# A change to a kernel

A Trainium2 kernel in Tile for eight cores. Each change is traced through the code before it is run; then its result is given, and at the end why.

## The inputs

From the reference program:

~~~python
D_MODEL = 1024
BATCH = 1
SEQ = 256
DEPTH = 2
D_MIX = D_MODEL
CONV_CH = D_MIX // 2
SGU_CH = D_MIX - CONV_CH
CONV_GROUPS = 8
SGU_HEADS = 4
SGU_HEAD_DIM = SGU_CH // SGU_HEADS
CONV_WIDTH = 31
CHUNK = 128
D_IN = 2 * CONV_CH + 2 * SGU_CH
D_FF = 2816
N_EXPERTS = 8
TOP_K = 2
N_DENSE = (DEPTH + 1) // 2
N_MOE = DEPTH // 2
EPS = 1e-6
kernel_name = "hybrid_conv_gmlp_moe_block"
_drawn_inputs = setup_float32
def setup_float32(seed: int = 0) -> dict:
    key = jax.random.key(0)
    ks = jax.random.split(key, 24)
    nrm = lambda k, shp, s: jax.random.normal(k, shp, jnp.float32) * s
    L = DEPTH
    return {
        "x": nrm(ks[0], (BATCH, SEQ, D_MODEL), 1.0),
        "norm_mix": 1.0 + nrm(ks[1], (L, D_MODEL), 0.05),
        "w_in": nrm(ks[2], (L, D_MODEL, D_IN), D_MODEL ** -0.5),
        "conv_w": nrm(ks[3], (L, CONV_WIDTH, 1, CONV_CH), CONV_WIDTH ** -0.5),
        "conv_b": nrm(ks[4], (L, CONV_CH), 0.02),
        "conv_ng": 1.0 + nrm(ks[5], (L, CONV_CH), 0.05),
        "conv_nb": nrm(ks[6], (L, CONV_CH), 0.02),
        "sgu_ng": 1.0 + nrm(ks[7], (L, SGU_CH), 0.05),
        "sgu_nb": nrm(ks[8], (L, SGU_CH), 0.02),
        "sgu_w": nrm(ks[9], (L, SGU_HEADS, CHUNK, CHUNK), CHUNK ** -0.5),
        "sgu_b": 1.0 + nrm(ks[10], (L, SGU_HEADS, CHUNK), 0.1),
        "w_out": nrm(ks[11], (L, D_MIX, D_MODEL), D_MIX ** -0.5),
        "norm_ffn": 1.0 + nrm(ks[12], (L, D_MODEL), 0.05),
        "ffn_wg": nrm(ks[13], (N_DENSE, D_MODEL, D_FF), D_MODEL ** -0.5),
        "ffn_wu": nrm(ks[14], (N_DENSE, D_MODEL, D_FF), D_MODEL ** -0.5),
        "ffn_wd": nrm(ks[15], (N_DENSE, D_FF, D_MODEL), D_FF ** -0.5),
        "moe_router": nrm(ks[16], (N_MOE, D_MODEL, N_EXPERTS), D_MODEL ** -0.5),
        "moe_wg": nrm(ks[17], (N_MOE, N_EXPERTS, D_MODEL, D_FF), D_MODEL ** -0.5),
        "moe_wu": nrm(ks[18], (N_MOE, N_EXPERTS, D_MODEL, D_FF), D_MODEL ** -0.5),
        "moe_wd": nrm(ks[19], (N_MOE, N_EXPERTS, D_FF, D_MODEL), D_FF ** -0.5),
        "norm_final": 1.0 + nrm(ks[20], (D_MODEL,), 0.05),
    }
def setup_float32(seed=0):
    import zlib
    import numpy as np
    out = dict(_drawn_inputs(seed))
    spreads = {}
    factors = {'conv_nb': 3.632, 'sgu_nb': 3.929}
    for name, (base, spread) in spreads.items():
        noise = np.random.default_rng([zlib.crc32(name.encode()), seed]).standard_normal(out[name].shape)
        drawn = base * np.exp(spread * noise) if base else spread * noise
        out[name] = __import__('jax').numpy.asarray(drawn.astype(out[name].dtype))
    for name, factor in factors.items():
        out[name] = (out[name] * factor).astype(out[name].dtype)
    return out
def setup_inputs():
    return {k: jnp.asarray(v).astype(jnp.bfloat16) for k, v in setup_float32(0).items()}
~~~

## The kernel

This version passes the check below. Parts that the changes do not touch are left out, as marked.

~~~python
import numpy as np
import concourse.bass as bass
from concourse import mybir
from concourse.masks import make_identity, make_upper_triangular
BF = mybir.dt.bfloat16
F32 = mybir.dt.float32
I32 = mybir.dt.int32
U32 = mybir.dt.uint32
AF = mybir.ActivationFunctionType
OP = mybir.AluOpType
G = [list(range(8))]
EPS = 1e-6
def input_shard_spec():
    c = ("core_a", "core_b", "hbm")
    p = ("core_a", "core_b")
    return {
        "conv_w": (None, None, None, c),
        "conv_b": (None, c),
        "conv_ng": (None, c),
        "conv_nb": (None, c),
        "sgu_ng": (None, c),
        "sgu_nb": (None, c),
# ... lines 23 to 31 left out
def kernel(tc, ins, outs):
    nc = tc.nc
    E = mybir.EngineType
    with tc.manual_schedule(engines={E.PE, E.Activation, E.DVE, E.SP}):
        _body(tc, ins, outs)
def _body(tc, ins, outs):
    nc = tc.nc
    ET = mybir.EngineType
    sy, ac, ve, pe, gp = nc.sync, nc.scalar, nc.vector, nc.tensor, nc.gpsimd
    with tc.sbuf_pool(name="const", bufs=1) as cp, tc.sbuf_pool(name="wk", bufs=1) as wk, \
            tc.sbuf_pool(name="wt", bufs=1) as wt, tc.psum_pool(name="ps", bufs=4) as pp, tc.psum_pool(name="pg", bufs=1) as gpool:
        def ps(dt=F32):
            n = 512 if dt == F32 else 1024
            return pp.tile([128, n], dt, name="b")
        gbk = [gpool.tile([128, 512], F32, name=f"g{j}") for j in range(4)]
        gps = [gbk[j // 2][:, (j % 2) * 256:(j % 2) * 256 + 256] for j in range(8)]
        xin = wk.tile([128, 2, 1024], BF, name="xin", tag="A")
# ... lines 49 to 54 left out
        def gate(d, after):
            tc.add_manual_dep(d.ins, after.ins.name, mybir.DependencyInfo(mybir.DependencyClass.Sync, mybir.DependencyReason.DATA), reason="pace")
        def load_win(l, after=None, v=None):
            src = ins["w_in"][l].rearrange("(k p) e -> p k e", p=128)
            if not v:
                win.append(wt.tile([128, 8, 320], BF, name=f"win{l}", tag="win"))
            w = win[l]
            parts = ((128, pid * 64 + 512, 64), (0, pid * 64, 64), (64, pid * 64 + 1024, 64), (192, (pid // 2) * 128 + 1536, 128))
            for lo, col, m in parts if v is None else parts[3:] if v else parts[:3]:
                d = sy.dma_start(out=w[:, :, lo:lo + m], in_=src[:, :, bass.ds(col, m)])
                if after is not None:
                    gate(d, after)
                    after = None
        def load_wou(l, after=None):
            wo = wt.tile([128, 1024], BF, name=f"wou{l}", tag="wou")
            wou.append(wo)
            d = sy.dma_start(out=wo[0:64, :], in_=ins["w_out"][l][bass.ds(pid * 64, 64), :])
            if after is not None:
                gate(d, after)
            sy.dma_start(out=wo[64:128, :], in_=ins["w_out"][l][bass.ds(pid * 64 + 512, 64), :])
        load_win(0)
        pv = wk.tile([64, 128], BF, name="pv", tag="nsq")
        ve.memset(pv[:], 0.0)
        pw = wk.tile([64, 128], BF, name="pw", tag="nh0")
        ve.memset(pw[:], 0.0)
        pw1 = wk.tile([4, 128], BF, name="pw1", tag="nh1")
        ve.memset(pw1[:], 0.0)
        dmy = cp.tile([128, 8], F32, name="dmy")
        ve.memset(dmy[:], 1.0)
        epst = cp.tile([128, 1], F32, name="epst")
        ve.memset(epst[:], EPS)
        cwv = ins["conv_w"][:].rearrange("l j o c -> l j (o c)")
        pn = wk.tile([16, 128], BF, name="pn", tag="mcs")
        ac.dma_start(out=pn[:], in_=ins["norm_mix"][:].rearrange("l (k p) -> (l k) p", p=128))
        ac.activation(dmy[:, 0:1], dmy[:, 1:2], AF.Abs_reciprocal_sqrt)
        ac.dma_start(out=pv[32:63, 0:64], in_=cwv[0])
        ac.dma_start(out=pv[32:47, 64:128], in_=cwv[0, 16:31])
        snb = wk.tile([128, 2, 64], BF, name="snb")
        cbr = cp.tile([128, 128], BF, name="cbr")
        ve.memset(cbr[:], 0.0)
        ac.dma_start(out=cbr[0:1, :], in_=ins["conv_b"][:].rearrange("(o l) d -> o (l d)", o=1))
        sgw = wk.tile([128, 2, 128], BF, name="sgw")
        sgb = wk.tile([1, 2, 128], BF, name="sgb")
        xow = [wk.tile([32, 512], BF, name=f"xow{x}", tag=f"pay{x}") for x in range(2)]
        rtr = wk.tile([8, 128, 8], BF, name="rtr", tag="ag1A")
        wg0 = wt.tile([128, 8, 352], BF, name="wg0", tag="wg0")
        wu0 = wt.tile([128, 8, 352], BF, name="wu0", tag="wu0")
        wd0 = wt.tile([128, 3, 1024], BF, name="wd0", tag="wd0")
# ... lines 103 to 106 left out
        def half(w, src, h):
            sy.dma_start(out=w[:, 4 * h:4 * h + 4], in_=src[512 * h:512 * h + 512].rearrange("(k p) f -> p k f", p=128))
        def xown(x):
            sy.dma_start(out=xow[x][:], in_=ins["x"][0][bass.ds(pid * 32, 32), x * 512:(x + 1) * 512])
# ... lines 111 to 127 left out
        for e in range(2):
            mwg.append(wt.tile([128, 8, 1408], BF, name=f"mwg{e}"))
            mwu.append(wt.tile([128, 8, 1408], BF, name=f"mwu{e}"))
        for q in range(4):
            mwd[0].append(wt.tile([128, 3, 1024], BF, name=f"mwd0_{q}"))
        idn = cp.tile([128, 128], BF, name="idn")
        make_identity(nc, idn[:])
        one = cp.tile([128, 128], BF, name="one")
        gp.memset(one[:], 1.0)
        idf = cp.tile([128, 128], F32, name="idf")
        make_identity(nc, idf[:])
        onef = cp.tile([128, 128], F32, name="onef")
        gp.memset(onef[:], 1.0)
        cpad = wk.tile([128, 286], BF, name="cpad")
        gp.memset(cpad[:], 0.0)
        cen = cp.tile([128, 64], F32, name="cen")
# ... lines 144 to 147 left out
        nhalf = cp.tile([128, 2], F32, name="nhalf")
        gp.memset(nhalf[:], -0.5)
        om = cp.tile([128, 128], BF, name="om")
        gp.memset(om[:], 1.0 / 1024)
        upi = cp.tile([128, 128], BF, name="upi")
        make_upper_triangular(nc, upi[:], 1.0, diag=True)
        ups = cp.tile([128, 128], BF, name="ups")
        make_upper_triangular(nc, ups[:], 1.0, diag=False)
        iot = cp.tile([128, 256], BF, name="iot")
        gp.iota(iot[:], pattern=[[1, 256]], base=0, channel_multiplier=0, allow_small_or_imprecise_dtypes=True)
        io8 = cp.tile([32, 8], F32, name="io8")
        gp.iota(io8[:], pattern=[[1, 8]], base=0, channel_multiplier=0, allow_small_or_imprecise_dtypes=True)
        cnti = cp.tile([1, 4], I32, name="cnti")
        def table(f):
            ac.activation(dmy[:, 0:1], dmy[:, 1:2], f)
        def warm(n, bank=0):
            for _ in range(n):
                pe.matmul(gps[bank].rearrange("p (a b) -> p a b", a=2), lhsT=idn[:],
                          rhs=idn[:].unsqueeze(1).broadcast_to([128, 2, 128]), start=True, stop=True)
# ... lines 167 to 180 left out
        def feed(t, after=None):
            first = True
            while moe_q and t >= 0.2:
# ... lines 184 to 199 left out
                if isinstance(dst, tuple):
                    e, q, c = dst
                    if e == 1 and q // 3 >= len(mwd[1]):
                        mwd[1].append(wt.tile([128, 3, 1024], BF, name=f"mwd1_{q // 3}", tag=("wg0", "wu0", "wd0", "mwd1_3")[q // 3]))
# ... lines 204 to 208 left out
        def evac(i, out, in_):
            if i % 2 == 0:
                return ve.tensor_copy(out, in_)
            return ac.copy(out, in_)
        HALF = ((0, 4), (4, 8))
        THIRD = ((0, 4), (4, 6), (6, 8))
        def a2a(send, name, cuts=HALF):
            tg = {"a": "recv0", "c": "recv1", "e": "recv0", "z": "recv1"}[name]
            recv = [wk.tile([128, 8, 32 * (k1 - k0)], BF, name=f"recv{name}{x}", tag=f"{tg}{x}") for x, (k0, k1) in zip("ABC", cuts)]
            n = len(cuts)
            with tc.collective(replica_groups=G, shared_outs=[r[:] for r in recv], sems=n, stream=name) as cc:
                inc = [cc.remote_dma_broadcast_einops(recv[x][:], send[x][:], remote_sem=cc.sems[x], rearrange="R p S f -> S p R f") for x in range(n)]
                for x in range(n):
                    cc.wait_inc(cc.sems[x], inc[x], acquire=[recv[x][:]])
            return recv
        def allgather(mine, name, kmajor=False):
            tg = {"b": "ag0", "d": "ag1"}[name]
            al = [wk.tile([128, 8, 128], BF, name=f"ag{name}{x}", tag=f"{tg}{x}") for x in "AB"]
            with tc.collective(replica_groups=G, shared_outs=[r[:] for r in al], sems=2, stream=name) as cc:
# ... lines 228 to 234 left out
                for x in range(2):
                    cc.wait_inc(cc.sems[x], inc[x], acquire=[al[x][:]])
            return al
        def residual(xold):
            p = [ps(), ps()]
            for x in range(2):
                pe.matmul(p[x][:, 0:128], lhsT=idf[:], rhs=xold[:, x * 128:(x + 1) * 128], start=True, stop=False)
            return p
        def add_parts(recv, p, g, name, cuts=HALF, dt=F32):
            sq = wk.tile([128, 256], BF, name="sq" + name, tag="nsq")
            xg = wk.tile([128, 8, 32], dt, name="xg" + name, tag="nxg")
            for (k0, k1), r in zip(cuts, recv):
                x, c0 = k0 // 4, 32 * (k0 % 4)
                for s in range(8):
                    pe.matmul(p[x][:, c0:c0 + 32 * (k1 - k0)], lhsT=idn[:], rhs=r[:, s, :], start=False, stop=(s == 7 and k1 % 4 == 0))
                if k1 % 4 == 0:
                    ac.activation(sq[:, x * 128:(x + 1) * 128], p[x][:, 0:128], AF.Square)
                    ve.tensor_tensor(out=xg[:, 4 * x:4 * x + 4, :], in0=p[x][:, 0:128].rearrange("p (k t) -> p k t", t=32),
                                     in1=g[:, 4 * x:4 * x + 4].unsqueeze(2).broadcast_to([128, 4, 32]), op=OP.mult)
            return sq, xg
        def saver(p, name):
            def save():
                xn = wk.tile([128, 256], F32, name="x" + name, tag="xn" + str(int(name) % 2))
                for x in range(2):
                    ve.tensor_copy(xn[:, x * 128:(x + 1) * 128], p[x][:, 0:128])
                return xn
            return save
        def sum_norm(recv, p, g, name):
            pm = ps()
            sq, xg = add_parts(recv, p, g, name)
            for k in range(8):
                pe.matmul(pm[:, 0:32], lhsT=om[:], rhs=sq[:, k * 32:(k + 1) * 32], start=(k == 0), stop=(k == 7))
            rs = wk.tile([128, 32], F32, name="rs" + name, tag="nrs")
            ac.activation(rs[:], pm[:, 0:32], AF.Abs_reciprocal_sqrt, bias=epst[:])
            h = [wk.tile([128, 128], BF, name=f"h{name}{x}", tag=f"nh{x}") for x in range(2)]
            for x in range(2):
                last[0] = ve.tensor_tensor(out=h[x][:].rearrange("p (k t) -> p k t", t=32), in0=xg[:, 4 * x:4 * x + 4, :],
                                           in1=rs[:].unsqueeze(1).broadcast_to([128, 4, 32]), op=OP.mult)
            return saver(p, name), h
        def rstd_tok(sq, pm, name):
            for k in range(8):
                pe.matmul(pm[0:32, 0:1], lhsT=sq[:, k * 32:(k + 1) * 32], rhs=om[:, 0:1], start=(k == 0), stop=(k == 7))
            rs = wk.tile([32, 1], F32, name="rt" + name, tag="nrs")
            ac.activation(rs[:], pm[0:32, 0:1], AF.Abs_reciprocal_sqrt, bias=epst[0:32, :])
            return rs
        last = [None]
        def send_tile(name, cuts=HALF):
            send = [wk.tile([128, 8, 32 * (k1 - k0)], BF, name=f"send{name}{x}", tag=f"send{x}") for x, (k0, k1) in enumerate(cuts)]
            return send, [t[:].rearrange("p s (k t) -> p k s t", t=32) for t in send]
        def bank(j, i):
            return gps[2 * j + i]
        def evac_bank(j, sv):
            last[0] = evac(j, sv[j // 2][:, 2 * (j % 2):2 * (j % 2) + 2], gbk[j][:].rearrange("p (i s t) -> p i s t", i=2, t=32))
        def mixer(l, hT, hC, R=None, r0=None):
            w = win[l]
            pg, pau = ps(), ps()
            gm = 64 if R is not None else 128
            pvs = [ps(), ps()]
            def mm_g(k):
                pe.matmul(pg[0:gm, 0:256], lhsT=w[:, k, 128:128 + gm], rhs=hT(k), start=(k == 0), stop=(k == 7))
            def mm_au(k):
                pe.matmul(pau[:, 0:256], lhsT=w[:, k, 0:128], rhs=hT(k), start=(k == 0), stop=(k == 7))
            def mm_v(k, n):
                pe.matmul(pvs[n][:, 0:128], lhsT=hC(k, n), rhs=w[:, k, 192:320], start=(k == 0), stop=(k == 7))
            th = wk.tile([64, 256], F32, name=f"th{l}", tag="mA")
            vg = wk.tile([128, 2, 128], F32, name=f"vg{l}", tag="mB")
            if R is not None:
# ... lines 302 to 307 left out
                pgR = wk.tile([64, 256], F32, name="pgR", tag="mD")
                ve.tensor_tensor(out=pgR[:], in0=pg[0:64, 0:256], in1=Rb[0:64, :], op=OP.mult)
                ac.activation(th[:], pgR[:], AF.Tanh, scale=0.5)
                for k in range(8):
                    mm_au(k)
                wst0 = consts1(0)
                for n in range(2):
                    for k in range(8):
                        mm_v(k, n)
                    ac.activation(vg[:, n, :], pvs[n][:, 0:128], AF.Gelu, scale=r0[:, n:n + 1])
            else:
                for k in range(4):
                    mm_g(k)
                for k in range(4):
                    mm_au(k)
                for k in range(4, 8):
                    mm_g(k)
                ac.activation(th[:], pg[0:64, 0:256], AF.Tanh, scale=0.5)
                for k in range(4, 8):
                    mm_au(k)
# ... lines 328 to 331 left out
            ug = wk.tile([128, 256], F32, name=f"ug{l}", tag="mC")
            if R is not None:
                th2 = wk.tile([64, 256], F32, name="th2", tag="mD")
                ve.scalar_tensor_tensor(out=th2[:], in0=th[:], scalar=1.0, in1=Rb[0:64, :], op0=OP.add, op1=OP.mult)
                for t0, t1 in ((0, 136), (136, 256)):
                    ve.tensor_tensor(out=cpad[0:64, 30 + t0:30 + t1], in0=th2[:, t0:t1], in1=pau[0:64, t0:t1], op=OP.mult)
                    ve.tensor_tensor(out=cpad[64:128, 14 + t0:14 + t1], in0=th2[:, t0:t1], in1=pau[0:64, t0:t1], op=OP.mult)
                ve.tensor_tensor(out=ug[64:128, :], in0=pau[64:128, 0:256], in1=Rb[64:128, :], op=OP.mult)
                ac.activation(ug[64:128, :], ug[64:128, :], AF.Gelu)
                wst0()
            else:
                for t0, t1 in ((0, 136), (136, 256)):
                    ve.scalar_tensor_tensor(out=cpad[0:64, 30 + t0:30 + t1], in0=th[:, t0:t1], scalar=1.0, in1=pau[0:64, t0:t1], op0=OP.add, op1=OP.mult)
                    ve.scalar_tensor_tensor(out=cpad[64:128, 14 + t0:14 + t1], in0=th[:, t0:t1], scalar=1.0, in1=pau[0:64, t0:t1], op0=OP.add, op1=OP.mult)
                ac.activation(ug[64:128, :], pau[64:128, 0:256], AF.Gelu)
            table(AF.Silu)
            pc = ps()
            for n in range(2):
                o = pc[:, n * 64:(n + 1) * 64]
                pe.matmul(o, lhsT=one[:], rhs=cbr[:, l * 64:(l + 1) * 64], start=True, stop=False)
                for j in range(16):
                    pe.matmul(o, lhsT=cpad[:, n * 128 + j:n * 128 + j + 128], rhs=cw[l][:, j, :], start=False, stop=(j == 15))
            st = wk.tile([128, 4, 6], F32, name=f"st{l}", tag="mst")
            mv = wk.tile([128, 4, 2], F32, name=f"mv{l}", tag="mmv")
            ev = wk.tile([128, 4], F32, name=f"ev{l}", tag="mev")
            rv = wk.tile([128, 4], F32, name=f"rv{l}", tag="mrv")
            def stats(srcs, q):
                for n in range(2):
                    ve.bn_stats(st[:, q + n, :], srcs[n])
                for n in range(2):
                    ve.bn_aggr(mv[:, q + n, :], st[:, q + n, :])
                ve.tensor_scalar(out=ev[:, q:q + 2], in0=mv[:, q:q + 2, 1], scalar1=EPS, scalar2=None, op0=OP.add)
                gp.tensor_tensor(out=rv[:, q:q + 2], in0=ev[:, q:q + 2], in1=nhalf[:], op=OP.pow)
# ... lines 365 to 368 left out
            for n in range(2):
                ve.tensor_scalar(out=vh[:, n, 64:128], in0=vg[:, n, bass.ds(voff, 64)], scalar1=mv[:, n, 0:1], scalar2=rv[:, n:n + 1], op0=OP.subtract, op1=OP.mult)
            for n in range(2):
                ve.tensor_scalar(out=cn[:, n, 0:64], in0=pc[:, n * 64:(n + 1) * 64], scalar1=mv[:, 2 + n, 0:1], scalar2=rv[:, 2 + n:3 + n], op0=OP.subtract, op1=OP.mult)
            warm((8, 11)[l])
            if R is not None:
                post_conv()
            psp = ps()
            yT = wk.tile([128, 256], BF, name=f"yT{l}", tag="myT")
            for n in range(2):
                pe.matmul(psp[:, n * 128:(n + 1) * 128], lhsT=vh[:, n, :], rhs=wsT[l][:], start=True, stop=True)
            warm((1, 3)[l])
            ptc = ps(BF)
            for n in range(2):
                pe.transpose(ptc[:, n * 128:(n + 1) * 128], cn[:, n, :], idn[:])
            warm(6)
            ac.activation(yT[0:64, :], ptc[0:64, 0:256], AF.Silu, bias=par3[0:64, 2 + l:3 + l], scale=par3[0:64, l:l + 1])
            t2 = wk.tile([128, 2, 128], F32, name=f"t2{l}", tag="mB")
            ve.scalar_tensor_tensor(out=t2[64:128], in0=psp[64:128, 0:256].rearrange("p (n t) -> p n t", n=2),
                                    scalar=par3[64:128, l:l + 1], in1=Bt[l][64:128, :].unsqueeze(1).broadcast_to([64, 2, 128]),
                                    op0=OP.mult, op1=OP.add)
            ve.tensor_tensor(out=yT[64:128, :], in0=t2[64:128].rearrange("p n t -> p (n t)"), in1=ug[64:128, :], op=OP.mult)
            send, sv = send_tile(f"m{l}")
            for j in range(4):
                for i in range(2):
                    pe.matmul(bank(j, i), lhsT=wou[l][:, (2 * j + i) * 128:(2 * j + i + 1) * 128], rhs=yT[:], start=True, stop=True)
                evac_bank(j, sv)
            table(AF.Abs_reciprocal_sqrt)
            return send
        warm(4)
        ssq = wk.tile([128, 2], F32, name="ssq")
        junk = wk.tile([128, 2, 1024], BF, name="junk", tag="B")
        for c in range(2):
            ac.activation(junk[:, c, :], xin[:, c, :], AF.Square, accum_out=ssq[:, c:c + 1])
        r0 = wk.tile([128, 2], F32, name="r0")
        ac.activation(r0[:], ssq[:], AF.Abs_reciprocal_sqrt, bias=epst[:], scale=1.0 / 1024)
        table(AF.Gelu)
        par = cp.tile([128, 64], F32, name="par")
        par2 = cp.tile([128, 64], F32, name="par2")
        par3 = cp.tile([128, 4], F32, name="par3")
        gffn = [par2[:, 0:8], par2[:, 8:16]]
        gfin = par2[:, 16:24]
        hT0 = wk.tile([128, 8, 256], BF, name="hT0", tag="C")
        parn = cp.tile([128, 16], F32, name="parn")
        gmix = [parn[:, 0:8], parn[:, 8:16]]
        ppn = gps[6].bitcast(BF)
        pe.transpose(ppn[:, 0:16], pn[:], idn[0:16, 0:16])
        ve.tensor_copy(parn[:], ppn[:, 0:16])
        for c in range(2):
            for x in range(2):
                p = ps(BF)
                for k in range(4):
                    pe.transpose(p[:, k * 128:(k + 1) * 128], xin[:, c, (4 * x + k) * 128:(4 * x + k + 1) * 128], idn[:])
                ve.tensor_tensor(out=hT0[:, 4 * x:4 * x + 4, c * 128:(c + 1) * 128], in0=p[:, 0:512].rearrange("p (k t) -> p k t", k=4),
                                 in1=gmix[0][:, 4 * x:4 * x + 4].unsqueeze(2).broadcast_to([128, 4, 128]), op=OP.mult)
        ppv = gps[2].bitcast(BF)
        pe.transpose(ppv[:, 0:64], pv[:], idn[0:64, 0:64])
        dg = wk.tile([128, 2, 128], F32, name="dg", tag="nxg")
        for n in range(2):
            ve.tensor_scalar(out=dg[:, n, :], in0=idn[:], scalar1=r0[:, n:n + 1], scalar2=None, op0=OP.mult)
        ve.tensor_copy(par[:], ppv[:, 0:64])
        warm(4)
        cw = [cp.tile([128, 16, 64], BF, name=f"cw{l}") for l in range(2)]
        wsT = [cp.tile([128, 128], BF, name=f"wsT{l}") for l in range(2)]
        Bt = [cp.tile([128, 128], F32, name=f"Bt{l}") for l in range(2)]
        def build_cw(l):
            eng = gp
            eng.tensor_tensor(out=cw[l][:], in0=cen[:].unsqueeze(1).broadcast_to([128, 16, 64]),
                              in1=(par, par2)[l][:, 32:48].unsqueeze(2).broadcast_to([128, 16, 64]), op=OP.mult)
        def consts1(l):
            pt = gps[2].bitcast(BF)
            pe.transpose(pt[:, 0:128], sgw[:, l, :], idn[:])
            return lambda: ve.tensor_tensor(out=wsT[l][:], in0=pt[:, 0:128], in1=upi[:], op=OP.mult)
        def consts2(l):
            pB = gps[3]
            pe.matmul(pB[64:128, 0:128], lhsT=snb[:, l, :], rhs=wsT[l][:], start=True, stop=False)
            pe.matmul(pB[64:128, 0:128], lhsT=one[0:1, 0:64], rhs=sgb[0:1, l, :], start=False, stop=True)
            ve.tensor_copy(Bt[l][64:128, :], pB[64:128, 0:128])
        build_cw(0)
        vc = wk.tile([128, 2, 2, 128], BF, name="vc", tag="Gm")
# ... lines 449 to 451 left out
        Rb = wk.tile([128, 256], F32, name="Rb", tag="xn1")
        def bcast_r():
            pR = gps[4]
            for n in range(2):
                pe.matmul(pR[:, n * 128:(n + 1) * 128], lhsT=onef[:], rhs=dg[:, n, :], start=True, stop=True)
            return pR
        def post_conv():
            ppw = gps[6].bitcast(BF)
            pe.transpose(ppw[:, 0:4], pw1[:], idn[0:4, 0:4])
            ve.tensor_copy(par3[:], ppw[:, 0:4])
        feed(0.95)
        send = mixer(0, lambda k: hT0[:, k, :], lambda k, n: hT0[:, k, n * 128:(n + 1) * 128], R=bcast_r, r0=r0)
        recv = a2a(send, "a")
        pxo = ps(BF)
        for k in range(8):
            pe.transpose(pxo[:, k * 32:(k + 1) * 32], xow[k // 4][:, (k % 4) * 128:(k % 4) * 128 + 128], idn[0:32, 0:32])
        xT = wk.tile([128, 256], F32, name="xT0", tag="xn0")
        ve.tensor_copy(xT[:], pxo[:, 0:256])
        ppw = gps[6].bitcast(BF)
        pe.transpose(ppw[:, 0:64], pw[:], idn[0:64, 0:64])
        ve.tensor_copy(par2[:], ppw[:, 0:64])
        pr = residual(xT)
        warm(2)
        load_win(1, last[0], False)
        feed(0.6)
        sv1, h1 = sum_norm(recv, pr, gffn[0], "1")
        table(AF.Silu)
        x1 = sv1()
        ag1 = allgather(h1, "b")
        a1 = [t[:].rearrange("p s (k t) -> p k s t", t=32) for t in ag1]
        load_win(1, last[0], True)
        load_wou(1)
        feed(7.65)
        wst1 = consts1(1)
        wst1()
        warm(8)
        act = wk.tile([128, 3, 256], BF, name="act0", tag="C")
        kk = [128, 128, 96]
        def gu(f, pq, k0, k1):
            m = kk[f]
            for u, wsrc in enumerate((wg0, wu0)):
                for k in range(k0, k1):
                    pe.matmul(pq[u][0:m, 0:256], lhsT=wsrc[:, k, f * 128:f * 128 + m], rhs=a1[k // 4][:, k % 4], start=(k == 0), stop=(k == 7))
        def glu(f, pq):
            m = kk[f]
            sg = wk.tile([128, 256], F32, name=f"sg{f}", tag=f"sgm{f}")
            ac.activation(sg[0:m, :], pq[0][0:m, 0:256], AF.Silu)
            ve.tensor_tensor(out=act[0:m, f, :], in0=sg[0:m, :], in1=pq[1][0:m, 0:256], op=OP.mult)
        pq = [[ps(), ps()], [ps(), ps()], [gbk[2], gbk[3]]]
        gu(0, pq[0], 0, 4)
        gu(1, pq[1], 0, 4)
# ... lines 503 to 508 left out
        send, sv = send_tile("f")
        fl = ps()
        def down(j, i, q):
            k = 2 * j + i
            pe.matmul(bank(j, i) if k < 7 else fl[:, 0:256], lhsT=wd0[0:kk[q], q, k * 128:(k + 1) * 128], rhs=act[0:kk[q], q, :], start=(q == 0), stop=(q == 2))
        for j in range(2):
            for q in range(2):
                down(j, 0, q)
        for j in range(4):
            for q in range(2 if j < 2 else 0, 3):
                down(j, 0, q)
            if j == 3:
# ... lines 521 to 525 left out
            if j < 3:
                evac_bank(j, sv)
        table(AF.Abs_reciprocal_sqrt)
        recv = a2a(send, "c")
        feed(3.05, last[0])
        build_cw(1)
        rtf = cp.tile([128, 8, 8], F32, name="rtf")
        prt = gps[4].bitcast(BF)
        for e in range(8):
            pe.transpose(prt[:, e * 8:(e + 1) * 8], rtr[:, :, e], idn[0:8, 0:8])
        ve.tensor_copy(rtf[:], prt[:, 0:64].rearrange("p (e k) -> p k e", e=8))
        pr = residual(x1)
        warm(6)
        sv2, h2 = sum_norm(recv, pr, gmix[1], "2")
        table(AF.Gelu)
        x2 = sv2()
        a2 = allgather(h2, "d", True)
        feed(9.25, last[0])
        consts2(1)
        warm(12)
        a2v = [t[:].rearrange("p r f -> p (r f)").rearrange("p (k n) -> p k n", k=4) for t in a2]
        send = mixer(1, lambda k: a2v[k // 4][:, k % 4], lambda k, n: a2v[k // 4][:, k % 4, n * 128:(n + 1) * 128])
        recv = a2a(send, "e")
        feed(3.8, last[0])
        pr = residual(x2)
        warm(10)
        pm = ps()
        sq, xg = add_parts(recv, pr, gffn[1], "3")
        sv3 = saver(pr, "3")
        h3b = wk.tile([128, 256], BF, name="h3b")
        for x in range(2):
            ve.tensor_copy(h3b[:, x * 128:(x + 1) * 128].rearrange("p (k t) -> p k t", t=32), xg[:, 4 * x:4 * x + 4, :])
        rs3 = rstd_tok(sq, pm, "3")
        pl = gbk[1]
        for k in range(8):
            pe.matmul(pl[0:32, 0:8], lhsT=xg[:, k, :], rhs=rtf[:, k, :], start=(k == 0), stop=(k == 7))
        pth = [gbk[2][:].bitcast(BF), gbk[3][:].bitcast(BF)]
        for k in range(8):
            pe.transpose(pth[k // 4][0:32, (k % 4) * 128:(k % 4 + 1) * 128], h3b[:, k * 32:(k + 1) * 32], idn[:])
        pay = [wk.tile([32, 512], BF, name=f"pay{x}", tag=f"pay{x}") for x in range(2)]
        for x in range(2):
            ac.activation(pay[x][:], pth[x][0:32, 0:512], AF.Copy, scale=rs3[:])
        table(AF.Silu)
        lg = wk.tile([32, 8], F32, name="lg")
        ve.tensor_scalar(out=lg[:], in0=pl[0:32, 0:8], scalar1=rs3[:], scalar2=None, op0=OP.mult)
        m8 = wk.tile([32, 8], F32, name="m8")
        ve.max(m8[:], lg[:])
        i8 = wk.tile([32, 8], U32, name="i8")
        ve.max_index(i8[:], m8[:], lg[:])
        dl = wk.tile([32, 1], F32, name="dl")
        ve.tensor_tensor(out=dl[:], in0=m8[:, 0:1], in1=m8[:, 1:2], op=OP.subtract)
        oh = wk.tile([32, 2, 8], F32, name="oh")
        ve.tensor_tensor(out=oh[:], in0=io8[:].unsqueeze(1).broadcast_to([32, 2, 8]), in1=i8[:, 0:2].unsqueeze(2).broadcast_to([32, 2, 8]), op=OP.is_equal)
        gd = wk.tile([32, 8], BF, name="gd")
        sd = wk.tile([32, 8], F32, name="sd")
        oa = wk.tile([32, 8], F32, name="oa")
        ig = ve.tensor_tensor(out=gd[:], in0=oh[:, 0, :], in1=oh[:, 1, :], op=OP.add)
        ve.tensor_tensor(out=oa[:], in0=oh[:, 0, :], in1=oh[:, 1, :], op=OP.subtract)
        ve.tensor_scalar(out=sd[:], in0=oa[:], scalar1=dl[:], scalar2=None, op0=OP.mult)
        x3 = sv3()
        hall = [wk.tile([128, 2, 512], BF, name=f"hall{x}", tag=f"ag1{x}") for x in "AB"]
        gall = wk.tile([128, 2, 8], BF, name="gall")
        sall = wk.tile([128, 2, 8], F32, name="sall")
        with tc.collective(replica_groups=G, shared_outs=[hall[0][:], hall[1][:], gall[:], sall[:]], sems=4, stream="h") as cc:
            pat = dict(repeat="R (p c) f -> S (R p) c f", sizes={"c": 2})
            inc = [cc.remote_dma_broadcast_einops(gall[:], gd[:], remote_sem=cc.sems[0], **pat),
                   cc.remote_dma_broadcast_einops(hall[0][:], pay[0][:], remote_sem=cc.sems[1], **pat),
                   cc.remote_dma_broadcast_einops(hall[1][:], pay[1][:], remote_sem=cc.sems[2], **pat),
                   cc.remote_dma_broadcast_einops(sall[:], sd[:], remote_sem=cc.sems[3], **pat)]
            for x, t in enumerate((gall, hall[0], hall[1], sall)):
                cc.wait_inc(cc.sems[x], inc[x], acquire=[t[:]])
        feed(100, ig)
        warm(10)
        off = (vpid // 2) * 2
        pk = ps()
        pkv = pk[:, 0:24].rearrange("p (j e) -> p j e", e=8)
        m0, m1 = gall[:, 0, :], gall[:, 1, :]
        pe.matmul(pkv[:, 2], lhsT=one[:], rhs=m0, start=True, stop=False)
        pe.matmul(pkv[:, 2], lhsT=one[:], rhs=m1, start=False, stop=True)
        pe.matmul(pkv[:, 0], lhsT=ups[:], rhs=m0, start=True, stop=True)
        pe.matmul(pkv[:, 1], lhsT=ups[:], rhs=m1, start=True, stop=False)
        pe.matmul(pkv[:, 1], lhsT=one[:], rhs=m0, start=False, stop=True)
        warm(5)
        mf = wk.tile([128, 2, 2], F32, name="mf")
        ve.tensor_copy(mf[:], gall[:, :, bass.ds(off, 2)])
        cnt = wk.tile([1, 2], I32, name="cnt")
        cnt2 = wk.tile([1, 3], I32, name="cnt2")
        ve.tensor_scalar(out=cnt[0:1, 0:2], in0=pkv[0:1, 2, bass.ds(off, 2)], scalar1=64.0, scalar2=None, op0=OP.max)
        po = wk.tile([128, 6], F32, name="po")
        ve.tensor_copy(po[:].rearrange("p (j e) -> p j e", e=2), pkv[:, :, bass.ds(off, 2)])
        gt = wk.tile([128, 2, 2], F32, name="gt")
        P = wk.tile([128, 2, 2, 256], BF, name="P", tag="send0")
        PG = wk.tile([128, 2, 2, 256], BF, name="PG", tag="send1")
        nE = {}
        def load_shapes(i, engines):
            for eng, et in engines:
                _, v = nc.values_load_multi_w_load_instructions((cnt, cnt2)[i // 2][0:1, 0:3 if i == 2 and eng is pe else 2], engines=(et,), min_val=1, max_val=256,
                                                                skip_runtime_bounds_check_because="a count of 0/1 flags over 256 tokens, clamped from below when written")
                eng.move_shape([eng.shape_register(i), eng.shape_register(i + 1)], [[(1, v[0])], [(1, v[1])]])
# ... lines 625 to 630 left out
                for e in range(2):
                    nE[(eng, e) if i == 0 else (eng, "b2", e)] = eng.shape_register(i + e)
        def build_p(e):
            for c in range(2):
                ve.tensor_scalar(out=P[:, c, e, :], in0=iot[:], scalar1=po[:, 2 * c + e:2 * c + e + 1], scalar2=mf[:, c, e:e + 1], op0=OP.is_equal, op1=OP.mult)
        build_p(0)
        load_shapes(0, ((pe, ET.PE), (ac, ET.Activation), (ve, ET.DVE)))
        hse = [wk.tile([128, 8, 256], BF, name="hs0", tag="A"), wk.tile([128, 8, 256], BF, name="hs1", tag="B")]
        sgt = []
        for i in range(3):
            t = wk.tile([128, 256], F32, name=f"sgm{i}", tag=f"sgm{i}")
            gp.memset(t[:], 0.0)
            sgt.append(t)
        ys = [[wk.tile([128, 1024], BF, name=f"ys{e}{x}", tag=("ag0", "recv0")[e] + x) for x in "AB"] for e in range(2)]
        for e in range(2):
            gp.memset(ys[e][1][:], 0.0)
        def dyn_copy(i, e, out, in_):
            if i % 2 == 0:
                ve.tensor_copy(out.shape_from_register(nE[(ve, e)]), in_.shape_from_register(nE[(ve, e)]))
            else:
                ac.activation(out.shape_from_register(nE[(ac, e)]), in_.shape_from_register(nE[(ac, e)]), AF.Copy)
        def gather(e):
            r = nE[(pe, e)]
            for j in range(4):
                p = ps()
                for i in range(2):
                    k = 2 * j + i
                    for c in range(2):
                        pe.matmul(p[:, i * 256:(i + 1) * 256].shape_from_register(r), lhsT=hall[k // 4][:, c, (k % 4) * 128:(k % 4) * 128 + 128],
                                  rhs=P[:, c, e, :].shape_from_register(r), start=(c == 0), stop=(c == 1))
                for i in range(2):
                    dyn_copy(i, e, hse[e][:, 2 * j + i, :], p[:, i * 256:(i + 1) * 256])
        aTs = [wk.tile([128, 11, 256], BF, name=f"aT{e}", tag="C" if e == 0 else "Cx") for e in range(1)]
        def gate_up(e, f, aT):
            r = nE[(pe, e)]
            p = [gps[2 * (f % 4)], gps[2 * (f % 4) + 1]]
            for u, wsrc in enumerate((mwg[e], mwu[e])):
                for k in range(8):
                    pe.matmul(p[u].shape_from_register(r), lhsT=wsrc[:, k, f * 128:(f + 1) * 128],
                              rhs=hse[e][:, k, :].shape_from_register(r), start=(k == 0), stop=(k == 7))
            sg = sgt[f % 3]
            ac.activation(sg[:].shape_from_register(nE[(ac, e)]), p[0].shape_from_register(nE[(ac, e)]), AF.Silu)
            ve.tensor_tensor(out=aT[:, f, :], in0=sg[:], in1=p[1], op=OP.mult)
        Gm = wk.tile([128, 2, 2, 256], BF, name="Gm", tag="Gm")
        def build_pg():
            sdl = wk.tile([128, 2, 2], F32, name="sdl")
            ve.tensor_copy(sdl[:], sall[:, :, bass.ds(off, 2)])
            ac.activation(sdl[:], sdl[:], AF.Tanh, scale=0.5)
            ve.scalar_tensor_tensor(out=gt[:], in0=sdl[:], scalar=1.0, in1=mf[:], op0=OP.add, op1=OP.mult)
            for e in range(2):
                for c in range(2):
                    gp.tensor_scalar(out=PG[:, c, e, :], in0=P[:, c, e, :], scalar1=gt[:, c, e:e + 1], scalar2=0.5, op0=OP.mult, op1=OP.mult)
        def build_g():
            for e in range(2):
                p = ps(BF)
                for b in range(2):
                    for c in range(2):
                        pe.transpose(p[:, b * 256 + c * 128:b * 256 + c * 128 + 128], PG[:, c, e, b * 128:(b + 1) * 128], idn[:])
                for b in range(2):
                    evac(b, Gm[:, e, b, :].rearrange("p (q c) -> p c q", c=2), p[:, b * 256:(b + 1) * 256].rearrange("p (c q) -> p c q", c=2))
        def down_j(e, aT, yd, j, split=None):
            r = nE[(pe, e)]
            for i in range(2):
                k = 2 * j + i
                o = split[i] if split else bank(j, i)
                for f in range(11):
                    pe.matmul(o.shape_from_register(r), lhsT=mwd[e][f // 3][:, f % 3, k * 128:(k + 1) * 128],
                              rhs=aT[:, f, :].shape_from_register(r), start=(f == 0), stop=(f == 10))
                if split:
                    evac(i + 1, yd[:, k, :], o)
            if not split:
                evac(j, yd[:, 2 * j:2 * j + 2, :], gbk[j][:].rearrange("p (i t) -> p i t", i=2))
        def slotmajor(e, j, yd):
            for b in range(2):
                p = ps(BF)
                for i in range(2):
                    o, w = p[:, i * 128:(i + 1) * 128], idn[:]
                    if b == 1:
                        o, w = (t.shape_from_register(nE[(pe, "t2", e)]) for t in (o, w))
                    pe.matmul(o, lhsT=yd[:, 2 * j + i, b * 128:(b + 1) * 128], rhs=w, is_transpose=True, start=True, stop=True)
                o, q = ys[e][b][:, j * 256:(j + 1) * 256], p[:, 0:256]
                if b == 0:
                    ve.tensor_copy(o, q)
                else:
                    r = nE[(ac, "b2", e)]
                    ac.activation(o.shape_from_register(r), q.shape_from_register(r), AF.Copy)
        def comb(e, b, o, k, first, last):
            q = Gm[:, e, b, :]
            if b == 1:
                o = o.shape_from_register(nE[(pe, "b2", e)])
                q = q.shape_from_register(nE[(pe, "b2", e)])
            pe.matmul(o, lhsT=ys[e][b][:, k * 128:(k + 1) * 128], rhs=q, start=first, stop=last)
        def comb_k(o, k):
            comb(0, 0, o, k, True, False)
            comb(0, 1, o, k, False, False)
            comb(1, 0, o, k, False, False)
            comb(1, 1, o, k, False, True)
        n2 = wk.tile([1, 3], F32, name="n2")
        gp.tensor_scalar(out=n2[:, 0:2], in0=po[0:1, 4:6], scalar1=128.5, scalar2=255.0, op0=OP.is_gt, op1=OP.mult)
        gp.tensor_tensor(out=n2[:, 2:3], in0=po[0:1, 4:5], in1=po[0:1, 5:6], op=OP.add)
        gp.tensor_scalar(out=n2[:, 2:3], in0=n2[:, 2:3], scalar1=150.0, scalar2=255.0, op0=OP.is_lt, op1=OP.mult)
        gp.tensor_scalar(out=cnt2[:], in0=n2[:], scalar1=1.0, scalar2=None, op0=OP.add)
        gather(0)
# ... lines 734 to 743 left out
        yd0 = wk.tile([128, 8, 256], BF, name="yd0", tag="A")
        for j in range(4):
            down_j(0, aT, yd0, j)
        aT = wk.tile([128, 11, 256], BF, name="aT1", tag="C")
        def idle(n, bk):
            for _ in range(n):
                pe.matmul(bk[:, 0:256].shape_from_register(nE["idle"]), lhsT=idn[:], rhs=iot[:].shape_from_register(nE["idle"]), start=True, stop=True)
        for f in range(8):
            gate_up(1, f, aT)
            if 1 <= f <= 4:
                slotmajor(0, f - 1, yd0)
            if f == 5:
                pz = [ps() for _ in range(4)]
            if 5 <= f <= 7:
                idle(4, pz[3])
        r1 = nE[(pe, 1)]
        pu = ((pz[0], gbk[0]), (pz[1], gbk[1]), (pz[2], gbk[2]))
        def mm_u(f, k):
            for u, wsrc in enumerate((mwg[1], mwu[1])):
                pe.matmul(pu[f - 8][u][:, 0:256].shape_from_register(r1), lhsT=wsrc[:, k, f * 128:(f + 1) * 128],
                          rhs=hse[1][:, k, :].shape_from_register(r1), start=(k == 0), stop=(k == 7))
# ... lines 765 to 767 left out
        for f in range(8, 11):
# ... lines 769 to 771 left out
            ac.activation(sg[:].shape_from_register(nE[(ac, 1)]), pu[f - 8][0][:, 0:256].shape_from_register(nE[(ac, 1)]), AF.Silu)
            ve.tensor_tensor(out=aT[:, f, :], in0=sg[:], in1=pu[f - 8][1][:, 0:256], op=OP.mult)
        send, sv = send_tile("z", THIRD)
        yd1 = yd0
        oD = ((gbk[3], pz[3]), (gbk[0], gbk[1]))
        oc = (pz[2], gbk[2])
        def down_1(j, f0, f1):
            for f in range(f0, f1):
                for i in range(2):
                    k = 2 * j + i
                    pe.matmul(oD[j % 2][i][:, 0:256].shape_from_register(r1), lhsT=mwd[1][f // 3][:, f % 3, k * 128:(k + 1) * 128],
                              rhs=aT[:, f, :].shape_from_register(r1), start=(f == 0), stop=(f == 10))
            if f1 == 11:
                for i in range(2):
                    dyn_copy(i, 1, yd1[:, 2 * j + i, :], oD[j % 2][i][:, 0:256])
        def slot_j(j, bk):
            p = bk[:].bitcast(BF)
            for b in range(2):
                for i in range(2):
                    o, w = p[:, b * 256 + i * 128:b * 256 + (i + 1) * 128], idn[:]
                    if b == 1:
                        o, w = (t.shape_from_register(nE[(pe, "t2", 1)]) for t in (o, w))
                    pe.matmul(o, lhsT=yd1[:, 2 * j + i, b * 128:(b + 1) * 128], rhs=w, is_transpose=True, start=True, stop=True)
            ve.tensor_copy(ys[1][0][:, j * 256:(j + 1) * 256], p[:, 0:256])
            r = nE[(ac, "b2", 1)]
            ac.activation(ys[1][1][:, j * 256:(j + 1) * 256].shape_from_register(r), p[:, 256:512].shape_from_register(r), AF.Copy)
        def comb_e(e, k, o):
            for b in range(2):
                comb(e, b, o, k, e == 0 and b == 0, e == 1 and b == 1)
        oc = (pz[2], pz[1], gbk[2])
        oq = [(oc[q % 3] if q < 7 else gbk[3])[:, 0:256] for q in range(8)]
        def comb_0(q):
            comb_e(0, q, oq[q])
        def comb_1(q):
            comb_e(1, q, oq[q])
            x, k = (0, q) if q < 4 else (q // 2 - 1, q % 2)
            last[0] = evac(q, sv[x][:, k], oq[q].rearrange("p (s t) -> p s t", t=32))
        def down_3(f0, f1):
            for f in range(f0, f1):
                for i in range(2):
                    pe.matmul(oD[1][i][:, 0:128], lhsT=aT[:, f, 0:128], rhs=mwd[1][f // 3][:, f % 3, 768 + 128 * i:896 + 128 * i],
                              start=(f == 0), stop=(f == 10))
        def down_3b():
            r = nE[(pe, "b2", 1)]
            for f in range(11):
                pe.matmul(pz[0][:, 0:256].shape_from_register(r), lhsT=aT[:, f, 128:256],
                          rhs=mwd[1][f // 3][:, f % 3, 768:1024].shape_from_register(r), start=(f == 0), stop=(f == 10))
            r = nE[(ac, "b2", 1)]
            ve.tensor_copy(ys[1][0][:, 768:896], oD[1][0][:, 0:128])
            ac.copy(ys[1][0][:, 896:1024], oD[1][1][:, 0:128])
            ac.activation(ys[1][1][:, 768:1024].shape_from_register(r), pz[0][:, 0:256].shape_from_register(r), AF.Copy)
        idle(6, pz[3])
        down_1(0, 0, 8)
        comb_0(0)
        comb_0(1)
        idle(2, pz[0])
        down_1(0, 8, 11)
        down_1(1, 0, 3)
        comb_0(2)
        slot_j(0, pz[0])
        down_1(1, 3, 6)
        comb_1(0)
        comb_1(1)
        down_1(1, 6, 11)
        comb_0(3)
        down_1(2, 0, 3)
        slot_j(1, pz[0])
        comb_0(4)
        down_1(2, 3, 6)
        comb_1(2)
        comb_1(3)
        down_1(2, 6, 9)
        comb_0(5)
        down_1(2, 9, 11)
        comb_0(6)
        down_3(0, 3)
        slot_j(2, pz[0])
        comb_0(7)
        down_3(3, 9)
        comb_1(4)
        comb_1(5)
        down_3(9, 11)
        down_3b()
        for b in range(2):
            for q in (6, 7):
                comb(1, b, oq[q], q, False, b == 1)
        for q in (6, 7):
            last[0] = evac(q, sv[2][:, q % 2], oq[q].rearrange("p (s t) -> p s t", t=32))
        table(AF.Abs_reciprocal_sqrt)
        recv = a2a(send, "z", THIRD)
        pr = residual(x3)
        warm(3)
        pm = ps()
        sq, xg = add_parts(recv, pr, gfin, "4", THIRD, BF)
        rs4 = rstd_tok(sq, pm, "4")
        fin = [wk.tile([32, 256], BF, name=f"fin{x}", tag=f"sgm{x}" if x < 3 else "pay0") for x in range(4)]
        fall = [wk.tile([128, 2, 256], BF, name=f"fall{x}", tag=t) for x, t in enumerate(("ag0A", "ag0B", "recv0A", "recv0B"))]
        for x in range(2):
            pth = gbk[2 + x][:].bitcast(BF)
            for k in range(4):
                pe.transpose(pth[0:32, k * 128:(k + 1) * 128], xg[:, 4 * x + k, :], idn[:])
            for i in range(2):
                q = pth[0:32, i * 256:(i + 1) * 256]
                if x == 0:
                    ve.tensor_scalar(out=fin[i][:], in0=q, scalar1=rs4[:], scalar2=None, op0=OP.mult)
                else:
                    ac.activation(fin[2 + i][:], q, AF.Copy, scale=rs4[:])
        with tc.collective(replica_groups=G, shared_outs=[t[:] for t in fall], sems=4, stream="y") as cc:
            inc = [cc.remote_dma_broadcast_einops(fall[x][:], fin[x][:], remote_sem=cc.sems[x], repeat="R (p c) f -> S (R p) c f", sizes={"c": 2}) for x in range(4)]
            for x in range(4):
                cc.wait_inc(cc.sems[x], inc[x], acquire=[fall[x][:]])
        for x, eng in enumerate((gp, sy, gp, ac)):
            eng.dma_start(out=outs[0][0].rearrange("(q c) d -> q c d", c=2)[:, :, x * 256:(x + 1) * 256], in_=fall[x][:])
~~~

## The check

Each version is built for the chip and then run in the instruction-level simulator with its race detector on. The run must end, and the outputs must be finite and agree with the reference within bounds. A version can fail by a data race, a semaphore race, a deadlock, NaN or inf, wrong values, a read of memory that it has not written, or a refusal by the build. The simulator fills memory that was never written with NaN and refuses most reads of bytes that still belong to an earlier tile. Tile gives a tile its slot at its first write; tiles of one tag take their slots in the order in which the code first writes them, while other ready work may be reordered; a deadlock over slots is found when the kernel is built.

## Change 1, to the kernel above

~~~diff
--- before.py
+++ after.py
@@ -848,10 +848,10 @@
         slot_j(2, pz[0])
         comb_0(7)
         down_3(3, 9)
+        down_3(9, 11)
+        down_3b()
         comb_1(4)
         comb_1(5)
-        down_3(9, 11)
-        down_3b()
         for b in range(2):
             for q in (6, 7):
                 comb(1, b, oq[q], q, False, b == 1)
@@ -859,25 +859,37 @@
             last[0] = evac(q, sv[2][:, q % 2], oq[q].rearrange("p (s t) -> p s t", t=32))
         table(AF.Abs_reciprocal_sqrt)
         recv = a2a(send, "z", THIRD)
-        pr = residual(x3)
-        warm(3)
+        pr = [gbk[0], gbk[1], ps()]
+        for p, (k0, k1) in zip(pr, THIRD):
+            pe.matmul(p[:, 0:32 * (k1 - k0)], lhsT=idf[:], rhs=x3[:, 32 * k0:32 * k1], start=True, stop=False)
+        warm(3, 4)
         pm = ps()
-        sq, xg = add_parts(recv, pr, gfin, "4", THIRD, BF)
-        rs4 = rstd_tok(sq, pm, "4")
-        fin = [wk.tile([32, 256], BF, name=f"fin{x}", tag=f"sgm{x}" if x < 3 else "pay0") for x in range(4)]
+        sq = wk.tile([128, 256], BF, name="sq4", tag="nsq")
+        xg = wk.tile([128, 8, 32], BF, name="xg4", tag="nxg")
+        for p, (k0, k1), r in zip(pr, THIRD, recv):
+            n = k1 - k0
+            for i in range(8):
+                pe.matmul(p[:, 0:32 * n], lhsT=idn[:], rhs=r[:, i, :], start=False, stop=(i == 7))
+            ac.activation(sq[:, 32 * k0:32 * k1], p[:, 0:32 * n], AF.Square)
+            ve.tensor_tensor(out=xg[:, k0:k1, :], in0=p[:, 0:32 * n].rearrange("p (k t) -> p k t", t=32),
+                             in1=gfin[:, k0:k1].unsqueeze(2).broadcast_to([128, n, 32]), op=OP.mult)
+        pth = [gbk[2 + x][:].bitcast(BF) for x in range(2)]
+        def turn(x):
+            pe.transpose(pth[x][:, 0:128], xg[:, 4 * x:4 * x + 4, :].rearrange("p k t -> p (k t)"), idn[:])
+        for k in range(8):
+            pe.matmul(pm[:, 0:1], lhsT=sq[:, k * 32:(k + 1) * 32].unsqueeze(1).broadcast_to([128, 4, 32]), rhs=om[:, 0:1], start=(k == 0), stop=(k == 7))
+            if k == 3:
+                turn(0)
+        turn(1)
+        rs4 = wk.tile([128, 1], F32, name="rt4", tag="nrs")
+        ac.activation(rs4[:], pm[:, 0:1], AF.Abs_reciprocal_sqrt, bias=epst[:])
+        fin = [wk.tile([128, 128], BF, name=f"fin{x}", tag=f"sgm{x}") for x in range(2)]
+        ve.tensor_scalar(out=fin[0][:], in0=pth[0][:, 0:128], scalar1=rs4[:], scalar2=None, op0=OP.mult)
+        ve.tensor_scalar(out=fin[1][:], in0=pth[1][:, 0:128], scalar1=rs4[:], scalar2=None, op0=OP.mult)
         fall = [wk.tile([128, 2, 256], BF, name=f"fall{x}", tag=t) for x, t in enumerate(("ag0A", "ag0B", "recv0A", "recv0B"))]
-        for x in range(2):
-            pth = gbk[2 + x][:].bitcast(BF)
-            for k in range(4):
-                pe.transpose(pth[0:32, k * 128:(k + 1) * 128], xg[:, 4 * x + k, :], idn[:])
-            for i in range(2):
-                q = pth[0:32, i * 256:(i + 1) * 256]
-                if x == 0:
-                    ve.tensor_scalar(out=fin[i][:], in0=q, scalar1=rs4[:], scalar2=None, op0=OP.mult)
-                else:
-                    ac.activation(fin[2 + i][:], q, AF.Copy, scale=rs4[:])
         with tc.collective(replica_groups=G, shared_outs=[t[:] for t in fall], sems=4, stream="y") as cc:
-            inc = [cc.remote_dma_broadcast_einops(fall[x][:], fin[x][:], remote_sem=cc.sems[x], repeat="R (p c) f -> S (R p) c f", sizes={"c": 2}) for x in range(4)]
+            inc = [cc.remote_dma_broadcast_einops(fall[x][:], fin[x // 2][64 * (x % 2):64 * (x % 2) + 64, :], remote_sem=cc.sems[x],
+                                                  repeat="R (k p c) f -> S (R p) c (k f)", sizes={"c": 2, "k": 2}) for x in range(4)]
             for x in range(4):
                 cc.wait_inc(cc.sems[x], inc[x], acquire=[fall[x][:]])
         for x, eng in enumerate((gp, sy, gp, ac)):
~~~

### Trace

1. The hunks in order.
 - Hunk 1: `down_3(9, 11)` and `down_3b()` move above `comb_1(4)` and `comb_1(5)`. Touched: `gbk[0]`, `gbk[1]`, `pz[0]`, `pz[1]`, `gbk[2]`, `ys[1]`, `sv`.
 - Hunk 2a: the residual goes into three banks, `gbk[0]`, `gbk[1]`, `ps()`, and `warm(3)` becomes `warm(3, 4)`.
 - Hunk 2b: `add_parts` is inlined with one bank per third; tags `nsq`, `nxg`.
 - Hunk 2c: two 128x128 transposes replace eight; `pm` takes 128 rows through a broadcast `lhsT`; `rs4` grows to [128, 1], tag `nrs`.
 - Hunk 2d: `fin` becomes two [128, 128] tiles, tags `sgm0`, `sgm1`; tag `pay0` is no longer reused here.
 - Hunk 2e: the broadcast sources are 64-row slices, with a new pattern that has `k`.

2. Hunk 1, banks. `oq[q]` takes `oc[q % 3]` from `(pz[2], pz[1], gbk[2])`: q=4 is `pz[1]`, q=5 is `gbk[2]`, q=6 is `pz[2]`, and q=7 is `gbk[3]`. At the move, groups 4, 5, 6 and 7 are open in four distinct banks. `down_3` writes `oD[1]`, which is `gbk[0]` and `gbk[1]`; `down_3b` writes `pz[0]`. Does a `start=True` there clear an open group? The Trainium skill's PSUM page says `first_mm` clears bits in the bank holding the output, and none of these banks is shared with an open group. The previous user of `pz[0]` is `slot_j(2, pz[0])`, whose readers precede by a tracked dependency.

3. Hunk 1, data. `comb(1, b, o, 4)` reads `ys[1][b][:, 512:640]` and q=5 reads 640:768. Both come from `slot_j(2, ...)`, columns 512:768. `down_3b` writes 768:1024, needed only by q=6 and 7. No column is read early. `sv` entries for q=4,5 go to `x = q // 2 - 1 = 1`, k=0,1, which is unchanged.

4. Hunk 2a, slices. `THIRD` is (0,4), (4,6), (6,8). The first matmul reads `x3[:, 0:128]` into `gbk[0][:, 0:128]`, the second `x3[:, 128:192]` into `gbk[1][:, 0:64]`, the third `x3[:, 192:256]` into the new tile, columns 0:64. `x3` is F32 [128, 256], and `idf` is F32. The last readers of `gbk[0]` and `gbk[1]` are the two copies in `down_3b`; they are tracked on the same tiles, so the new writes wait.

5. Could `warm` destroy the residual? By default it writes `gps[0]`, which is `gbk[0][:, 0:256]`, with `start=True`; that would overwrite `pr[0]`. The diff passes bank 4: `gps[4]` is `gbk[4 // 2][:, 0:256]`, that is `gbk[2]`. Its earlier content, `oq[5]`, was read by `evac(5)` before. No `warm` call follows. The argument `4` closes this.

6. Slots of tag `b`, `bufs=4`. `pz[0..3]` held all four. Their last uses are `down_3b`, `comb_1(4)`'s evac, the final q=6 evac, and `down_1(2, 9, 11)`'s copies, all before the third residual. Only `pr[2]` and `pm` are then written. Two of four slots, and no later `ps()` call: no slot cycle.

7. Hunk 2b. `recv` shapes are [128, 8, 128], [128, 8, 64], [128, 8, 64]; `r[:, i, :]` has 32n columns, matching `p[:, 0:32 * n]`. For thirds n is 4, 2, 2. Each group starts with the residual and stops at i=7, alone in its bank. `sq[:, 0:128]`, 128:192, 192:256 fill all of `sq`; `xg[:, 0:4]`, 4:6, 6:8 fill all of `xg`. `gfin[:, k0:k1]` broadcasts to [128, n, 32]. ScalarE and VectorE read one bank, but through one tile, so the tracker orders them. The loop rebinds `p`, `r`, `n`, `i` in `_body`; the functions called afterwards, `turn` and the collective helpers, read none of those from the enclosing scope.

8. Hunk 2c, transposes. `turn(0)` takes `xg[:, 0:4, :]` flattened to [128, 128] bf16 and writes bf16 to `pth[0][:, 0:128]` in `gbk[2]`; `turn(1)` goes to `gbk[3]`. Element (32*kl + t, p) is feature (4x + kl)*128 + p of token t. Contiguous even runs of 2-byte elements are the safe transpose form by the skill. `gbk[3]` held `oq[7]`, already evacuated. `turn(0)` falls between k=3 and k=4 of the `pm` group: another bank, so its clearing does not touch `pm`.

9. The `lhsT`. `sq[:, k*32:(k+1)*32].unsqueeze(1).broadcast_to([128, 4, 32])` has free pattern [0, 4], [1, 32]: 128 stationary columns. Is it legal? Partition stays in dim 0, and a read with step 0 names nothing twice for writing. `warm` uses the same kind of broadcast, but as a moving operand; no printed line has a stepped-zero stationary operand. The Trainium skill does not say that it is barred. Output row 32*kl + t is the sum over k and p of sq/1024 for token t, repeated for kl = 0..3, exactly what rows of `pth` need. First k=0 starts, k=7 stops.

10. `rs4` reads `pm[:, 0:1]` with `epst[:]`, [128, 1]. The two `tensor_scalar` calls have one PSUM tensor input and an SBUF scalar; outputs are [128, 128] bf16. `fin` at 256 bytes per partition fits the `sgm` slots of [128, 256] F32, whose `sgt` users are done by f=10.

11. Hunk 2e, indices. For x=0 the source is `fin[0][0:64]`, for x=1 `fin[0][64:128]`, for x=3 `fin[1][64:128]`. Row 64*(x%2) + 32k + t holds feature block 4*(x//2) + 2*(x%2) + k = 2x + k, so feature 256x + 128k + f. The destination `(R p) c (k f)` has 8*16 = 128 rows, c=2, 2*128 = 256 columns, equal to `fall[x]`; t = 2p + c matches the output view `(q c)`. Sixty-four rows divide as k=2, p=16, c=2. Values agree.

12. Hunk 2e, addressing. In the old pattern the source walks p, c in flat partition order, with destination partitions in dim 0. With `k` ahead of `p` on the source and inside the free axis on the destination, one DMA would need a partition step in a later dim on one side. The skill's DMA page says a non-leading partition step mis-addresses. Whether the einops helper splits on `k` is not visible in the printed lines; splitting gives two legal copies of 32 rows. The wait uses the returned `inc[x]`, so a changed copy count carries into the wait; no constant is left stale.

13. Weighing. Banks, slots, shapes, columns and token order all close. The riskiest new access is the `k` regrouping in the broadcast pattern, closed for values by `sizes={"c": 2, "k": 2}` and for counting by `cc.wait_inc(cc.sems[x], inc[x], ...)`; its lowering stays unseen, and next comes the zero-step `lhsT`. Should either fail, a build refusal is likelier than wrong values. The forecast is that the version passes.

Verdict before the run: it passes the check (chance of passing: 74 in 100).

### Result

The version was refused by the build.

~~~text
AssertionError: matmul: the stationary operand (lhsT) lowers to [[256, 128], [0, 4], [1, 32]], which must be a [K, M] pattern with exactly one free dimension (got 3 dims including the partition dim); slice or rearrange lhsT so its free dims merge (the compiler back end: "RHS AP can only have one free dimension")
~~~

## Trying a fix

The message prints the lowered `lhsT` of the `pm` matmul. `[256, 128]` is the partition dimension over `sq4`'s 256-element rows, `[0, 4]` is the `broadcast_to` repeat, and `[1, 32]` is the token run. A stationary operand may have one free dimension, and a zero step followed by a unit step cannot merge into one. Change 1 set this off when it widened `pm` to 128 rows. Step 9 compared the access with `warm`, whose broadcast is a moving operand. One repair is to supply 128 adjacent columns per k, with the 32 squares repeated four times. The `Square` activation can write them that way, since only its read then has the zero step. The 2048 bytes per partition fit tag `C`, whose `aT1` has 5632. The flattened `xg` in `turn` does merge, so it stays.

~~~diff
--- before.py
+++ after.py
@@ -865,5 +865,5 @@
         warm(3, 4)
         pm = ps()
-        sq = wk.tile([128, 256], BF, name="sq4", tag="nsq")
+        sq = wk.tile([128, 8, 128], BF, name="sq4", tag="C")
         xg = wk.tile([128, 8, 32], BF, name="xg4", tag="nxg")
         for p, (k0, k1), r in zip(pr, THIRD, recv):
@@ -871,5 +871,6 @@
             for i in range(8):
                 pe.matmul(p[:, 0:32 * n], lhsT=idn[:], rhs=r[:, i, :], start=False, stop=(i == 7))
-            ac.activation(sq[:, 32 * k0:32 * k1], p[:, 0:32 * n], AF.Square)
+            ac.activation(sq[:, k0:k1, :].rearrange("p k (r t) -> p k r t", t=32),
+                          p[:, 0:32 * n].rearrange("p (k t) -> p k t", t=32).unsqueeze(2).broadcast_to([128, n, 4, 32]), AF.Square)
             ve.tensor_tensor(out=xg[:, k0:k1, :], in0=p[:, 0:32 * n].rearrange("p (k t) -> p k t", t=32),
                              in1=gfin[:, k0:k1].unsqueeze(2).broadcast_to([128, n, 32]), op=OP.mult)
@@ -878,5 +879,5 @@
             pe.transpose(pth[x][:, 0:128], xg[:, 4 * x:4 * x + 4, :].rearrange("p k t -> p (k t)"), idn[:])
         for k in range(8):
-            pe.matmul(pm[:, 0:1], lhsT=sq[:, k * 32:(k + 1) * 32].unsqueeze(1).broadcast_to([128, 4, 32]), rhs=om[:, 0:1], start=(k == 0), stop=(k == 7))
+            pe.matmul(pm[:, 0:1], lhsT=sq[:, k, :], rhs=om[:, 0:1], start=(k == 0), stop=(k == 7))
             if k == 3:
                 turn(0)
~~~

Each `sq[:, k, :]` is 128 columns at unit step, so the assertion is met, and row 32r + t of `pm` still sums token t. The activation has three free dimensions, as `evac_bank` already has on ScalarE. Tag `C` is free after the last reads of `aT1` in `down_3b`. The main risk is the broadcast with `k` ahead of `p`, which this refusal may have hidden. Chance of passing: 68 in 100.

The patched version was refused by the build.

~~~text
concourse._compat.FailWithoutRetryException: the broadcast trigger word walks at most two data dims; after merging this transfer needs 3: ["k", "p", "c"] (contiguous run: "f")
~~~

### A second try, on top of the first

The run shows that the first cause was right: the `lhsT` refusal is gone and a fault it hid now shows, the access that step 12 left open. The broadcast trigger walks two data dims. In `R (k p c) f -> S (R p) c (k f)` the source rows step by 32, 2 and 1 over k, p and c. On the destination k steps 128 elements, p a partition and c 256 elements, so nothing merges and `["k", "p", "c"]` remain. Change 1 brought this by stacking feature blocks on `fin`'s partitions. The repair tried here keeps each source row on its own partition, leaving one data dim. Two `fall` tiles of [128, 8, 128] do that: row 32k + t stays put, and the sender indexes the free axis. Regrouping then belongs to the output DMAs, one per 32 rows. Eight split sends would need more semaphores or shared ones.

~~~diff
--- before.py
+++ after.py
@@ -888,10 +888,11 @@
         ve.tensor_scalar(out=fin[0][:], in0=pth[0][:, 0:128], scalar1=rs4[:], scalar2=None, op0=OP.mult)
         ve.tensor_scalar(out=fin[1][:], in0=pth[1][:, 0:128], scalar1=rs4[:], scalar2=None, op0=OP.mult)
-        fall = [wk.tile([128, 2, 256], BF, name=f"fall{x}", tag=t) for x, t in enumerate(("ag0A", "ag0B", "recv0A", "recv0B"))]
-        with tc.collective(replica_groups=G, shared_outs=[t[:] for t in fall], sems=4, stream="y") as cc:
-            inc = [cc.remote_dma_broadcast_einops(fall[x][:], fin[x // 2][64 * (x % 2):64 * (x % 2) + 64, :], remote_sem=cc.sems[x],
-                                                  repeat="R (k p c) f -> S (R p) c (k f)", sizes={"c": 2, "k": 2}) for x in range(4)]
-            for x in range(4):
+        fall = [wk.tile([128, 8, 128], BF, name=f"fall{x}", tag=t) for x, t in enumerate(("ag0A", "ag0B"))]
+        with tc.collective(replica_groups=G, shared_outs=[t[:] for t in fall], sems=2, stream="y") as cc:
+            inc = [cc.remote_dma_broadcast_einops(fall[x][:], fin[x][:], remote_sem=cc.sems[x], repeat="R p f -> S p R f") for x in range(2)]
+            for x in range(2):
                 cc.wait_inc(cc.sems[x], inc[x], acquire=[fall[x][:]])
-        for x, eng in enumerate((gp, sy, gp, ac)):
-            eng.dma_start(out=outs[0][0].rearrange("(q c) d -> q c d", c=2)[:, :, x * 256:(x + 1) * 256], in_=fall[x][:])
+        for x in range(2):
+            for k, eng in enumerate((gp, sy, gp, ac)):
+                c0 = x * 512 + k * 128
+                eng.dma_start(out=outs[0][0].rearrange("(r t) d -> t r d", t=32)[:, :, c0:c0 + 128], in_=fall[x][32 * k:32 * k + 32, :, :])
~~~

The send now has one data dim, p, over 128-element runs. `fall[x][32k + t, r, f]` is token 32r + t, feature 512x + 128k + f, which is where the eight output DMAs put it. The [128, 8, 128] tiles match what these tags held for `allgather`. The risks are that the helper wants `sizes`, or a hidden fault in the simulator run, such as the new order of `down_3b`. Chance of passing: 76 in 100.

The patched version passed the check.

The run confirms both repairs together; the patched version was not run on a chip. It cures both faults and keeps the 128-row tiles, the bank per third and the moved `down_3b`, none of them tested alone. It gives up the 64-row sends: each output DMA now waits for a 512-column half instead of 256 columns. Eight output DMAs replace four, and each square is written four times. No other printed place needs mending.

## Why change 1 failed

The deciding rule comes from the message: `lhsT` must be a `[K, M]` pattern with exactly one free dimension, and two free dimensions merge only where the outer step equals the inner step times its count, here 1 x 32. Before the change `rstd_tok` passed a plain 32-column slice of `sq`.

The second rule is the broadcast trigger's: at most two data dims may remain after merging, and dims merge only where they do so on both sides. The old `R (p c) f -> S (R p) c f` had only p and c outside the contiguous run.

On a chip. The build refuses this version, so no program exists and nothing reaches a chip.

The trace in hindsight. Step 9 went wrong. It wrote the free pattern correctly, asked whether it was legal, and let it pass without a line that showed such an operand. It had itself noticed that `warm` broadcasts a moving operand, `rhs=idn[:].unsqueeze(1).broadcast_to([128, 2, 128])`, while its `lhsT` is the plain `idn[:]`. The printed `lhsT` operands of the passing kernel, such as `w[:, k, 0:128]` and `wd0[0:kk[q], q, k * 128:(k + 1) * 128]`, each leave one free run. That was a warning, though not the rule itself.

Step 12 left open whether the helper splits on `k`. The second run settles it: the helper does not split this transfer but refuses it. Step 13 rightly ranked the regrouping and the zero-step `lhsT` as the two riskiest accesses, and a build refusal as the likelier failure. Both were refused, so the forecast of a pass gave them too little weight.

To carry over. When a change puts a broadcast or a multi-dimensional view into a matmul's `lhsT`, write out its lowered pattern and check that the free dimensions merge into one; a broadcast accepted on `rhs` does not show that `lhsT` may have one. For a remote broadcast, count the data dims left after merging on both sides: more than two are refused.
